# A change to a kernel

A Trainium2 kernel in Tile. Each change is traced through the code before it is run; then its result is given, and at the end why.

## The inputs

From the reference program:

~~~python
D_MODEL = 1024
BATCH = 1
SEQ = 256
DEPTH = 2
D_MIX = 1024
M_HEADS = 4
M_HEAD_DIM = 96
M_WIDTH = M_HEADS * M_HEAD_DIM
M_CHUNK = 128
CONV_WIDTH = 4
A_HEADS = 6
A_NOPE = 64
A_ROPE = 32
A_QK_DIM = A_NOPE + A_ROPE
A_V_DIM = 64
A_WIDTH = A_HEADS * A_V_DIM
A_Q_RANK = 256
A_KV_RANK = 128
ROPE_THETA = 10000.0
Q_BLOCK = 128
C_GROUPS = 4
C_GROUP_DIM = 64
C_WIDTH = C_GROUPS * C_GROUP_DIM
C_CHUNK = 128
IN_SIZES = (M_WIDTH, M_WIDTH, M_WIDTH, M_WIDTH, M_HEADS, M_HEADS,
            A_Q_RANK, A_KV_RANK, A_ROPE, C_WIDTH, C_WIDTH)
D_IN = 4 * M_WIDTH + 2 * M_HEADS + A_Q_RANK + A_KV_RANK + A_ROPE + 2 * C_WIDTH
N_GROUPS = 4
EXPERTS_PER_GROUP = 8
N_EXPERTS = N_GROUPS * EXPERTS_PER_GROUP
TOP_K = 2
D_EXPERT = 256
MOE_BLOCK = 256
EPS = 1e-6
DEPTH_2 = 1
HEAD_DIM = 64
N_HEADS_MOBA = 8
N_HEADS_SB = 8
WIDTH_MOBA = N_HEADS_MOBA * HEAD_DIM
WIDTH_SB = N_HEADS_SB * HEAD_DIM
MOBA_BLOCK = 256
MOBA_TOPK = 3
MOBA_Q_CHUNK = 16
SB_Q_BLOCK = 128
REL_BUCKETS = 32
def setup_inputs(seed=0):
    out = dict(first_inputs(seed))
    for name, value in second_inputs(seed + 1).items():
        if name != "x":
            out[name + "_2"] = value
    return out
def setup_inputs(seed=0):
    import zlib
    import numpy as np
    out = dict(_drawn_inputs(seed))
    spreads = {}
    factors = {'m_conv_b': 3.403,
     'a_q_norm': 4.251,
     'a_q_head_norm': 4.554,
     'a_k_head_norm': 3.703,
     'c_v_norm': 8.0,
     'mix_out_norm': 3.014,
     'ffn_norm': 2.776,
     'b_group': 7.808,
     'b_expert': 4.423,
     'norm_w_2': 8.0,
     'merge_gate_b_2': 41.656,
     'q_norm_w_2': 8.0,
     'k_norm_w_2': 8.0,
     'rel_bias_2': 5.98}
    for name, (base, spread) in spreads.items():
        noise = np.random.default_rng([zlib.crc32(name.encode()), seed]).standard_normal(out[name].shape)
        drawn = base * np.exp(spread * noise) if base else spread * noise
        out[name] = jnp.asarray(drawn.astype(out[name].dtype))
    for name, factor in factors.items():
        out[name] = (out[name] * factor).astype(out[name].dtype)
    return out
~~~

## The kernel

This version passes the check below. Parts that the changes do not touch are left out, as marked.

~~~python
import math
from contextlib import ExitStack
import numpy as np
import concourse.bass as bass
import concourse.tile as tile
from concourse import mybir
from concourse._compat import with_exitstack
F32 = mybir.dt.float32
F32R = mybir.dt.float32r
BF = mybir.dt.bfloat16
I32 = mybir.dt.int32
AF = mybir.ActivationFunctionType
OP = mybir.AluOpType
AX = mybir.AxisListType.X
PSUM = bass.MemoryType.PSUM
L = 2
D = 1024
NEG = -1e30
EPS = 1e-6
NE = 32
SLOTS = 64
LATE = 6
N8 = dict(w=5, hi=2, lo=2, h=2, a=6, b=3, y=1, x=1)
N2 = dict(a=2, b=3, c=5)
NPS = dict(acc=4, a=2, b=2)
EARLY = (6, 8, 10)
W_IN_CHUNKS = (256, 256, 256, 256, 200, 192, 192, 96, 256, 256, 256)
W_IN_OFF = [0]
for _c in W_IN_CHUNKS:
    W_IN_OFF.append(W_IN_OFF[-1] + _c)
VC = dict(attn=0, ffn=8, mix=16, conv_w=24, conv_b=56, gate=64, aq=66, akv=68, qh=69, kh=70, bs=71)
NVC = 75
RC = dict(qr=0, kr=32, cv=64, bias=320)
NRC = 356
ORDER2 = (0, 1, 2, 3, 4, 5, 8, 9, 10, 11, 12, 13, 6, 7, 14, 15, 16, 17, 18, 19, 20, 21, 22, 23)
CC = {}
_o = 0
for _n, _w in (("ident", 128), ("le", 128), ("iota", 64), ("desc8", 8), ("desc4", 4), ("neg_gt", 128),
               ("neg_lt", 128), ("neg_ge", 128), ("lt", 128), ("tri", 128), ("bucket", 384), ("freq", 16)):
    CC[_n] = (_o, _o + _w)
    _o += _w
NCC = _o
NKEEP = CC["neg_gt"][0]
V2 = dict(norm=0, gb=8, qn=24, kn=25, rel=26)
NV2 = 34
INV_FREQ = None
def consts_array():
    c = np.zeros((128, NCC), np.float32)
    def put(n, a):
        lo, hi = CC[n]
        c[:a.shape[0], lo:hi] = a
    p = np.arange(128)[:, None]
    f = np.arange(128)[None, :]
    put("ident", (p == f).astype(np.float32))
    put("neg_gt", np.where(p > f, NEG, 0).astype(np.float32))
    put("neg_lt", np.where(p < f, NEG, 0).astype(np.float32))
    put("neg_ge", np.where(p >= f, NEG, 0).astype(np.float32))
    put("le", (p <= f).astype(np.float32))
    put("lt", (p < f).astype(np.float32))
    put("tri", np.where(p >= f, -1, 0).astype(np.float32))
    m = np.arange(384)
    dist = 255 - m
    n = np.maximum(dist, 0)
    nf = np.maximum(n, 1).astype(np.float64)
    large = np.minimum(16 + (np.log(nf / 16) / math.log(8) * 16).astype(np.int64), 31)
    bucket = np.where(n < 16, n, large)
    oh = np.zeros((33, 384), np.float32)
    oh[bucket, m] = (dist >= 0)
    oh[32] = np.where(dist >= 0, 0, NEG)
    put("bucket", oh)
    put("iota", np.broadcast_to(np.arange(1, 65, dtype=np.float32), (128, 64)))
    put("desc8", np.broadcast_to(8 - np.arange(8, dtype=np.float32), (128, 8)))
    put("desc4", np.broadcast_to(4 - np.arange(4, dtype=np.float32), (128, 4)))
    e = np.arange(0, 32, 2, dtype=np.float32) / np.float32(32)
    inv = np.float32(1.0) / np.power(np.float32(10000.0), e).astype(np.float32)
    put("freq", np.broadcast_to(inv, (128, 16)))
    return c
@with_exitstack
def block_kernel(ctx: ExitStack, tc: tile.TileContext, A, out, dbg=None):
    nc = tc.nc
    cp = ctx.enter_context(tc.tile_pool(name="consts", bufs=1))
    bp = ctx.enter_context(tc.tile_pool(name="big", bufs=1))
    sp = ctx.enter_context(tc.tile_pool(name="small", bufs=2))
    pp = ctx.enter_context(tc.tile_pool(name="psum", bufs=4, space=PSUM))
    dp = ctx.enter_context(tc.tile_pool(name="dram", bufs=1, space=bass.MemoryType.DRAM))
    def shaped(v, shape):
        if len(shape) == 3:
            return v.rearrange("p (a b) -> p a b", a=shape[1])
        if len(shape) == 4:
            return v.rearrange("p (a b c) -> p a b c", a=shape[1], b=shape[2])
        return v
    def big(tag, shape, dt=F32, name="b8"):
        n = int(np.prod(shape[1:]))
        assert n <= 2048
        t = bp.tile([128, 2048], dt, name=name, tag=f"b8_{tag}", bufs=N8[tag])
        return shaped(t[:, :n], shape)
    def bigs(tag, *shapes):
        t = bp.tile([128, 2048], F32, name="b8", tag=f"b8_{tag}", bufs=N8[tag])
        o, r = 0, []
        for sh in shapes:
            n = int(np.prod(sh[1:]))
            r.append(shaped(t[:, o:o + n], sh))
            o += n
        assert o <= 2048
        return r
    def mid(tag, shape, dt=F32, name="m2"):
        n = int(np.prod(shape[1:]))
        assert n <= 512
        t = bp.tile([128, 512], dt, name=name, tag=f"m2_{tag}", bufs=N2[tag])
        return shaped(t[:, :n], shape)
    shared = dict(o1="kr", o2="krs", rest="ka_", t8="kb_", slot="krr", wg="cos_qr", lg="sin_qr", lb="cos_kr", ab="sin_kr")
    def small(shape, dt=F32, name="t", bufs=1):
        return sp.tile(shape, dt, name=name, tag=shared.get(name, name), bufs=bufs)
    def mm(tag):
        return pp.tile([128, 512], F32, name="mm", tag=f"ps_{tag}", bufs=NPS[tag])
    def acc():
        return mm("acc")
    queue, loaded, nxt, lent = [], {}, [0], [False]
    free = ["w"] * N8["w"]
    def late(key, tag):
        return tag in ("x", "hi", "lo") and key[2] >= NE - LATE
    def pump():
        while nxt[0] < len(queue):
            key, ap = queue[nxt[0]]
            fit = [t for t in free if t == "w" or key[0] == "e" and not late(key, t)]
            if not fit:
                break
            tag = max(fit, key=lambda t: t != "w")
            free.remove(tag)
            t = bp.tile([128, 2048], F32, name="w", tag=f"b8_{tag}", bufs=N8[tag])
            nc.sync.dma_start(t[:, :ap.shape[1]], ap)
            loaded[key] = t[:, :ap.shape[1]], tag
            nxt[0] += 1
    def reclaim():
        free[:] = [t for t in free if t == "w"]
        lent[0] = False
    def lend(tag, n):
        lent[0] = True
        free.extend([tag] * n)
        pump()
    def take(key):
        return loaded[key][0]
    def done(*keys):
        for k in keys:
            t = loaded.pop(k)[1]
            if t == "w" or lent[0]:
                free.append(t)
        pump()
    def following(l):
        if l < L:
            return ("in", l, 0), A["w_in"][l][:, :8 * W_IN_OFF[1]]
        return ("in2", ORDER2[0]), A["w_in_2"][ORDER2[0]]
    for l in range(L):
        ex = []
        for i in range(NE // 2 + 1):
            for c in range(2):
                ex.extend((("e", l, e, c), A["w_e"][l, e, c]) for e in range(2 * i, min(2 * i + 2, NE)))
            ex.extend((("e", l, e, 2), A["w_e"][l, e, 2]) for e in range(max(2 * i - 2, 0), 2 * i))
        for i in range(len(W_IN_CHUNKS)):
            a, b = W_IN_OFF[i], W_IN_OFF[i + 1]
            if l == 0 or i:
                queue.append((("in", l, i), A["w_in"][l][:, 8 * a:8 * b]))
            if i == 1:
                queue.append((("u", l), A["w_u"][l]))
            if i in EARLY:
                queue.append(ex.pop(0))
        queue.extend((("out", l, i), A["w_out"][l][:, i * 2048:(i + 1) * 2048]) for i in range(4))
        ex.insert(len(ex) - 4, following(l + 1))
        queue.extend(ex)
    for i in ORDER2[1:]:
        queue.append((("in2", i), A["w_in_2"][i]))
    for n in ("w_up_a", "w_up_b"):
        for i in range(2):
            queue.append(((n, i), A[n][i]))
    for i in range(4):
        queue.append((("out2", i), A["w_out_2"][i]))
    split_keys = [k for k, _ in queue if k[0] not in "eu"]
    def split(w):
        n = w.shape[1]
        hi = big("hi", [128, n], F32R, name="whi")
        lo = big("lo", [128, n], F32R, name="wlo")
        for s_ in (slice(0, n // 2), slice(n // 2, n)):
            nc.scalar.activation(hi[:, s_], w[:, s_], AF.Copy)
            nc.vector.tensor_sub(lo[:, s_], w[:, s_], hi[:, s_].bitcast(F32))
        return hi, lo
    def bc(ap, axis, n):
        sh = list(ap.shape)
        sh.insert(axis, n)
        return ap.unsqueeze(axis).to_broadcast(sh)
    eng_i = [0]
    def copy(o, i):
        eng_i[0] ^= 1
        if eng_i[0]:
            nc.scalar.activation(o, i, AF.Copy)
        else:
            nc.vector.tensor_copy(o, i)
    def copy_scaled(o, i, s):
        eng_i[0] ^= 1
        if eng_i[0]:
            nc.scalar.activation(o, i, AF.Identity, bias=0.0, scale=s)
        else:
            nc.vector.tensor_scalar(o, i, s, None, op0=OP.mult)
    tap_n = [0]
    def tap(name, ap):
        if dbg is not None and name in dbg:
            nc.sync.dma_start(dbg[name], ap)
    def load_row(l):
        t = small([128, NRC], name="row", bufs=1)
        (nc.scalar if l else nc.sync).dma_start(t, A["row"][l:l + 1, :].to_broadcast([128, NRC]))
        row.append(t)
    C = cp.tile([128, NKEEP], F32, name="C")
    nc.scalar.dma_start(C[:, :128], A["consts"][:, :128])
    x = big("x", [128, 2, D], name="x")
    for j in range(2):
        nc.sync.dma_start(x[:, j], A["x"][j * 128:(j + 1) * 128])
    vec = [cp.tile([128, NVC], F32, name=f"vec{l}") for l in range(L)]
    nc.scalar.dma_start(vec[0], A["vec"][0])
    C0 = big("b", [128, NCC - NKEEP], name="C0")
    pos_i = cp.tile([128, 2], I32, name="pos_i")
    pump()
    v2 = cp.tile([128, NV2], F32, name="v2")
    nc.sync.dma_start(C0, A["consts"][:, NKEEP:])
    nc.sync.dma_start(pos_i, A["pos"].rearrange("(j p) -> p j", p=128))
    row = []
    load_row(0)
    nc.sync.dma_start(C[:, 128:], A["consts"][:, 128:NKEEP])
    nc.sync.dma_start(vec[1], A["vec"][1])
    nc.sync.dma_start(v2, A["vec2"])
    def cc(n):
        a, b = CC[n]
        return C[:, a:b] if b <= NKEEP else C0[:, a - NKEEP:b - NKEEP]
    ident = cc("ident")
    bfc = {n: cp.tile([128, 128], BF, name=f"bf_{n}") for n in ("ident", "neg_gt", "neg_lt", "neg_ge", "lt")}
    ones = cp.tile([128, 1], F32, name="ones")
    nc.vector.memset(ones, 1.0)
    nident = cp.tile([128, 4], F32, name="nident")
    nc.vector.tensor_scalar(nident[96:100], ident[96:100, 96:100], -1.0, None, op0=OP.mult)
    ones_bf = cp.tile([128, 1], BF, name="ones_bf")
    nc.vector.memset(ones_bf, 1.0)
    def rsqrt(v):
        n = v.shape[1]
        y, t = small([128, 24], name="rs_y", bufs=2)[:, :n], small([128, 24], name="rs_t", bufs=2)[:, :n]
        nc.vector.tensor_scalar(y.bitcast(I32), v.bitcast(I32), -0.5, 1597463007.0, op0=OP.mult, op1=OP.add)
        for i in range(3):
            nc.vector.scalar_tensor_tensor(t, y, -0.5, y, op0=OP.mult, op1=OP.mult)
            nc.vector.tensor_mul(t, t, v)
            nc.vector.scalar_tensor_tensor(v if i == 2 else y, t, 1.5, y, op0=OP.add, op1=OP.mult)
    def rsq(v, scale=1.0, eps=EPS):
        nc.vector.tensor_scalar(v, v, scale, eps, op0=OP.mult, op1=OP.add)
        rsqrt(v)
    dwide = dp.tile([128, 8, 384], F32, name="dwide")
    def bias_lines():
        relx = cp.tile([33, 8], F32, name="relx")
        nc.vector.tensor_copy(relx[:32], v2[:32, V2["rel"]:V2["rel"] + 8])
        nc.vector.memset(relx[32:33], 1.0)
        ps = mm("b")
        nc.tensor.matmul(ps[:8, :384], relx, cc("bucket")[:33], start=True, stop=True)
        line = mid("b", [128, 384], name="line")[:8]
        nc.vector.tensor_copy(line, ps[:8, :384])
        dline = dp.tile([8, 384], F32, name="dline")
        nc.scalar.dma_start(dline, line)
        nc.scalar.dma_start(dwide, bass.AP(tensor=dline.tensor, offset=dline.offset, ap=[[0, 128], [384, 8], [1, 384]]))
    sinT = cp.tile([128, 2, 16], F32, name="sinT")
    cosT = cp.tile([128, 2, 16], F32, name="cosT")
    def rope_tables():
        posf = cp.tile([128, 2], F32, name="posf")
# ... lines 267 to 271 left out
        BIG = 1.5 * 2.0 ** 23
# ... lines 273 to 284 left out
    def warm(n):
        ps = mm("b")
        for _ in range(n):
            nc.tensor.matmul(ps, ones_bf.to_broadcast([128, 128]), ones_bf.to_broadcast([128, 512]), start=True, stop=True)
    def add_x(po, scale=None):
        for n in range(2):
            for j in range(2):
                xa = x[:, j, n * 512:(n + 1) * 512]
                if scale is None:
                    nc.vector.tensor_add(xa, xa, po[j][n])
                else:
                    nc.vector.scalar_tensor_tensor(xa, po[j][n], scale, xa, op0=OP.mult, op1=OP.add)
    def square(s4, j, n):
        junk = mid("a", [128, 512], name="junk")
        nc.scalar.activation(junk, x[:, j, n * 512:(n + 1) * 512], AF.Square, scale=1.0 / 32,
                             accum_out=s4[:, j, n:n + 1])
    def norm(s4):
        r = small([128, 2], name="rx", bufs=2)
        nc.vector.scalar_tensor_tensor(r, s4[:, :, 0], EPS, s4[:, :, 1], op0=OP.add, op1=OP.add)
        rsqrt(r)
        return r
    def norm_stats():
        s4 = small([128, 2, 2], name="ss4")
        for n in range(2):
            for j in range(2):
                square(s4, j, n)
        return norm(s4)
    def across(r):
        ps = mm("b")
        for j in range(2):
            nc.tensor.matmul(ps[:, j * 128:(j + 1) * 128], r[:, j:j + 1].to_broadcast([128, 128]), ident, start=True,
                             stop=True)
        rb = small([128, 256], name="rb", bufs=1)
        nc.vector.tensor_copy(rb, ps[:, :256])
        return rb
    def transpose_x(gain):
        hT, lT = big("h", [128, 8, 256], F32R, name="hT"), big("h", [128, 8, 256], F32R, name="lT")
        for k2 in range(4):
            ps = mm("ab"[k2 % 2]).rearrange("p (a b) -> p a b", a=2)
            for a in range(2):
                k = 2 * k2 + a
                for j in range(2):
                    nc.tensor.transpose(ps[:, a, j * 128:(j + 1) * 128], x[:, j, k * 128:(k + 1) * 128], ident)
                hilo(hT[:, k], lT[:, k], ps[:, a], gain[:, k:k + 1])
        return hT, lT
    def hilo(h, l, src, scale):
        nc.scalar.activation(h, src, AF.Identity, bias=0.0, scale=scale)
        nc.vector.scalar_tensor_tensor(l, src, scale, h.bitcast(F32), op0=OP.mult, op1=OP.subtract)
    def mm3(ps, st, mv, first, last):
        nc.tensor.matmul(ps, st[0], mv[0], start=first, stop=False)
        nc.tensor.matmul(ps, st[0], mv[1], start=False, stop=False)
        nc.tensor.matmul(ps, st[1], mv[0], start=False, stop=last)
    def chan(ps, hT, w, c0, n, na=2, K=8):
        for k in range(K):
            for a in range(na):
                mm3(ps[:n, a], [t[:, k, c0 + a * n:c0 + (a + 1) * n] for t in w], [t[:, k] for t in hT],
                    k == 0 and a == 0, k == K - 1 and a == na - 1)
    def tokm(ps, hT, w, n, K=8):
        for k in range(K):
            for j in range(2):
                mm3(ps[:, j], [t[:, k, j * 128:(j + 1) * 128] for t in hT], [t[:, k, :n] for t in w],
                    k == 0 and j == 0, k == K - 1 and j == 1)
    ready = {}
    def prepare(key):
        if key not in ready:
            ready[key] = split(take(key))
            done(key)
    def chunks(key, k):
        prepare(key)
        i = split_keys.index(key) + 1
        if i < len(split_keys) and split_keys[i] in loaded and split_keys[i][:2] == key[:2]:
            prepare(split_keys[i])
        return [t.rearrange("p (k c) -> p k c", k=k) for t in ready.pop(key)]
    def mixer(l):
        if l:
            load_row(l)
        V, R = vec[l], row[l]
        def vc(n, w=1, lo=0, hi=128):
            return V[lo:hi, VC[n]:VC[n] + w]
        def win(i):
            return chunks(("in", l, i), 8)
# ... lines 366 to 390 left out
        w0 = win(0)
        pq = acc().rearrange("p (a b) -> p a b", a=2)
        chan(pq, hT, w0, 0, 128)
        cg, sq = bigs("a", [128, 3, 256], [128, 3, 256])
# ... lines 395 to 397 left out
        w1 = win(1)
        pk = acc().rearrange("p (a b) -> p a b", a=2)
        chan(pk, hT, w1, 0, 128)
        nc.scalar.activation(cg[:, 2], pk[:, 0], AF.Identity, bias=0.0, scale=vc("akv"))
# ... lines 402 to 498 left out
        for h3 in range(2):
            hs = range(3 * h3, 3 * h3 + 3)
            P = big("a", [128, 3, 384], name="P")
# ... lines 502 to 524 left out
            PT = big("a", [128, 3, 384], name="PT")
# ... lines 526 to 532 left out
        for j in range(2):
            ps = mm("a")[:, :384].rearrange("p (a b) -> p a b", a=6)
            for h in range(6):
                PT = PTs[h // 3][:, h % 3]
# ... lines 537 to 554 left out
        for i in range(2):
            w = win(2 + i)
            ps = acc().rearrange("p (a b) -> p a b", a=2)
            tokm(ps, hT, w, 256)
            xs = mid("c", [128, 2, 256], name="gx")
# ... lines 560 to 591 left out
        for ci, tiles in ((4, ((1, 100), (5, 100))), (5, ((4, 96), (2, 96))), (6, ((6, 96), (3, 96))),
                          (7, ((7, 96),))):
            w = win(ci)
            ps = acc().rearrange("p (a b) -> p a b", a=2)
            chan(ps, hT, w, 0, tiles[0][1], len(tiles))
            for a, (t, n) in enumerate(tiles):
                nc.vector.tensor_mul(cx[:n, t], ps[:n, a], rb[:n])
        G = slice(96, 100)
# ... lines 600 to 664 left out
        for i in range(3):
            w = win(8 + i)
            ps = acc().rearrange("p (a b) -> p a b", a=2)
            tokm(ps, hT, w, 256)
            nv = 192 if i < 2 else 0
# ... lines 670 to 705 left out
        lend("a", N8["a"] - 1)
        po = [[acc() for n in range(2)] for j in range(2)]
        r_ = Router(l)
        lend("b", N8["b"] - 2)
        def product(i, j, n):
            mm3(po[j][n], [t[:, order[i], j * 128:(j + 1) * 128] for t in (yh, yl)],
                [t[:, i % 2, n * 512:(n + 1) * 512] for t in wo], i == 0, i == 7)
        for i, k in enumerate(order):
# ... lines 714 to 724 left out
        for j in range(2):
            for n in range(2):
                for i in (6, 7):
                    product(i, j, n)
                s_ = slice(n * 512, (n + 1) * 512)
                nc.vector.tensor_add(x[:, j, s_], x[:, j, s_], po[j][n])
                r_.tokens(j, n)
        tap(f"x_mix{l}", x)
        return r_.route()
    class Router:
        def __init__(self, l):
            self.l = l
            self.rw = mid("c", [128, 8, 36], name="rw")
            nc.scalar.dma_start(self.rw, A["w_r"][l].rearrange("p (k c) -> p k c", k=8))
            g = vec[l][:, VC["ffn"]:VC["ffn"] + 8]
            nc.vector.tensor_mul(self.rw, self.rw, bc(g, 2, 36))
            self.xT = big("a", [128, 8, 256], name="xT")
            self.xh = big("b", [128, 2, D], F32R, name="xh")
            self.xl = big("b", [128, 2, D], F32R, name="xl")
            self.s4 = small([128, 2, 2], name="ss4")
        def tokens(self, j, n):
# ... lines 746 to 757 left out
            if n:
                for k in range(8):
                    nc.tensor.matmul(self.pl[:, j * 36:(j + 1) * 36], self.xT[:, k, j * 128:(j + 1) * 128], self.rw[:, k],
                                     start=k == 0, stop=k == 7)
            xh, xl = (t[:, j, n * 512:(n + 1) * 512] for t in (self.xh, self.xl))
            nc.scalar.activation(xh, xa, AF.Copy)
            nc.vector.tensor_sub(xl, xa, xh.bitcast(F32))
        def route(self):
            l, xh, xl, pt = self.l, self.xh, self.xl, self.pl
            R = row[l]
            warm(22)
# ... lines 769 to 797 left out
            def experts_of_groups():
                yield from first(o1, e0, m8, desc8, 3)
                nc.vector.scalar_tensor_tensor(rest.rearrange("p j g i -> p j (g i)"), o1.rearrange("p j g i -> p j (g i)"),
                                               -3e38, lb[:, :, 4:36], op0=OP.mult, op1=OP.add)
                yield
                yield from first(o2, rest, m8, desc8, 3)
            chains = [experts_of_groups(), first(ohg, lb[:, :, 0:4], mg_, desc4, 2)]
            while chains:
                for c in list(chains):
                    try:
                        next(c)
                    except StopIteration:
                        chains.remove(c)
            gb_ = bc(ohg, 3, 8)
            nc.vector.tensor_mul(o1, o1, gb_)
            nc.vector.tensor_mul(o2, o2, gb_)
            a1, a2 = (t.rearrange("p j g i -> p j (g i)") for t in (o1, o2))
            ab = t1([128, 2, 32], "ab", BF)
            nc.vector.tensor_add(ab, a1, a2)
            pr = mm("b")
            nc.tensor.matmul(pr[:, 0:32], bfc["lt"], ab[:, 0], start=True, stop=True)
            nc.tensor.matmul(pr[:, 32:64], ones_bf.to_broadcast([128, 128]), ab[:, 0], start=True, stop=False)
            nc.tensor.matmul(pr[:, 32:64], bfc["lt"], ab[:, 1], start=False, stop=True)
            nc.tensor.matmul(pr[:, 64:96], ones_bf.to_broadcast([128, 128]), ab[:, 0], start=True, stop=False)
            nc.tensor.matmul(pr[:, 64:96], ones_bf.to_broadcast([128, 128]), ab[:, 1], start=False, stop=True)
            slot = t1([128, 2, 32], "slot")
            nc.vector.scalar_tensor_tensor(slot, pr[:, :64].rearrange("p (j e) -> p j e", j=2), 1.0, ab,
                                           op0=OP.add, op1=OP.mult)
            mc, mci = t1([128, 1], "mc"), t1([1, 1], "mci", I32)
            nc.vector.tensor_reduce(mc, pr[:, 64:96], AX, OP.max)
            nc.vector.tensor_copy(mci, mc[0:1])
            gm, gs, gp, m12, cf = (t1([128, 2], n) for n in ("gm", "gs", "gp", "m12", "cf"))
            gex, s12 = t1([128, 2, 4], "gex"), t1([128, 2, 2], "s12")
            nc.vector.tensor_reduce(gm, lg[:, :, 0:4], AX, OP.max)
            nc.vector.tensor_sub(gex, lg[:, :, 0:4], bc(gm, 2, 4))
            nc.scalar.activation(gex, gex, AF.Exp)
            nc.vector.tensor_reduce(gs, gex, AX, OP.add)
            nc.vector.tensor_mul(gex, gex, ohg)
            nc.vector.tensor_reduce(gp, gex, AX, OP.add)
            for i, t in enumerate((a1, a2)):
                t8 = small([128, 2, 32], name="t8", bufs=1)
                nc.vector.tensor_mul(t8, t, lg[:, :, 4:36])
                nc.vector.tensor_reduce(s12[:, :, i], t8, AX, OP.add)
            nc.vector.tensor_reduce(m12, s12, AX, OP.max)
            nc.vector.tensor_sub(s12, s12, bc(m12, 2, 2))
            nc.scalar.activation(s12, s12, AF.Exp)
            nc.vector.tensor_reduce(cf, s12, AX, OP.add)
            nc.vector.tensor_mul(cf, cf, gs)
            nc.vector.reciprocal(cf, cf)
            nc.vector.tensor_mul(cf, cf, gp)
            nc.vector.tensor_mul(s12, s12, bc(cf, 2, 2))
            nc.vector.tensor_mul(s12, s12, bc(r2, 2, 2))
            wg = t1([128, 2, 32], "wg")
            for j in range(2):
                nc.vector.tensor_scalar(wg[:, j], a1[:, j], s12[:, j, 0:1], None, op0=OP.mult)
                nc.vector.scalar_tensor_tensor(wg[:, j], a2[:, j], s12[:, j, 1:2], wg[:, j], op0=OP.mult, op1=OP.add)
            whl = t1([128, 2, NE // 2, 6], "whl", F32R)
            rb_ = bc(rh, 2, NE // 2)
            nc.gpsimd.tensor_copy(whl[:, :, :, 4], rb_)
            nc.gpsimd.tensor_tensor(whl[:, :, :, 5], rb_, whl[:, :, :, 4].bitcast(F32), op=OP.subtract)
            for j in range(2):
                w2 = wg[:, j].rearrange("p (i e) -> p i e", e=2)
                nc.vector.tensor_copy(whl[:, j, :, 0:4:2], w2)
                nc.vector.tensor_sub(whl[:, j, :, 1:4:2], w2, whl[:, j, :, 0:4:2].bitcast(F32))
            most = nc.values_load(mci[0:1, 0:1], min_val=0, max_val=256)
            lend("hi", N8["hi"])
            lend("lo", N8["lo"])
            lend("x", 1)
            return xh, xl, whl, slot, most
    def experts(l, xh, xl, whl, slot):
        nonlocal x
        g = vec[l][:, VC["ffn"]:VC["ffn"] + 8]
        po = [[acc() for n in range(2)] for j in range(2)]
        Ps, gts, hs = {}, {}, {}
        X = big("h", [128, 8, 256], name="X")
        yhl = big("h", [128, 2, 2, 512], F32R, name="yhl")
        def onehot(q):
            P = Ps[q] = mid("c", [128, 2, 256], F32R, name="P")
            for j in range(2):
                nc.vector.tensor_tensor(P[:, j].rearrange("p (e s) -> p e s", e=4), bc(cc("iota"), 1, 4),
                                        bc(slot[:, j, 4 * q:4 * q + 4], 2, SLOTS), op=OP.is_equal)
        def gates(q):
            P = Ps[q]
            pg = mm("a")
            for p in range(2):
                for j in range(2):
                    nc.tensor.matmul(pg[:, 6 * p:6 * p + 6], P[:, j, p * 128:(p + 1) * 128], whl[:, j, 2 * q + p],
                                     start=j == 0, stop=j == 1)
            gs4 = small([128, 2, 3, 2], name="gs4", bufs=2)
            nc.vector.tensor_copy(gs4, pg[:, :12].rearrange("p (q e i) -> p q e i", q=2, e=3))
            gt = gts[q] = small([128, 2, 2], name="gt2", bufs=2)
            for a in range(2):
                s_ = slice(64 * a, 64 * a + 64)
                v = gs4[s_, :, a:3:2 - a]
                nc.vector.tensor_tensor(gt[s_], v[:, :, :, 0], v[:, :, :, 1], op=OP.add)
        def gather(q, k2s=range(4)):
            P = Ps[q]
            for k2 in k2s:
                ps = mm("a").rearrange("p (a b) -> p a b", a=2)
                for a in range(2):
                    k = 2 * k2 + a
                    i = 0
                    for t in (xh, xl):
                        for j in range(2):
                            nc.tensor.matmul(ps[:, a], t[:, j, k * 128:(k + 1) * 128], P[:, j], start=i == 0,
                                             stop=i == 3)
                            i += 1
                    copy_scaled(X[:, k], ps[:, a], g[:, k:k + 1])
        def keys(i):
            return [[("e", l, 2 * i + a, c) for c in range(3)] for a in range(2)]
        def hidden(i, mid_way):
            q, p = divmod(i, 2)
            kk_ = keys(i)
            ph = mm("b")
            for k in range(8):
                for a in range(2):
                    nc.tensor.matmul(ph[64 * a:64 * a + 64], X[:, k, (2 * p + a) * 64:(2 * p + a + 1) * 64],
                                     take(kk_[a][k // 4])[:, (k % 4) * 512:(k % 4 + 1) * 512], start=k == 0, stop=k == 7)
                if k == 3:
                    done(kk_[0][0], kk_[1][0])
                    mid_way()
            done(kk_[0][1], kk_[1][1])
            th = mid("a", [128, 256], name="eth")
            nc.scalar.activation(th, ph[:, :256], AF.Tanh, scale=gts[q][:, p, 1:2])
            h = hs[i] = mid("b", [128, 256], name="eh")
            nc.vector.scalar_tensor_tensor(h, th, 1.0, ph[:, :256], op0=OP.add, op1=OP.mult)
            nc.vector.scalar_tensor_tensor(h, h, gts[q][:, p, 0:1], ph[:, 256:], op0=OP.mult, op1=OP.mult)
        def turn(i):
            q, p = divmod(i, 2)
            h = hs[i]
            pT = mm("a")
            for c in range(2):
                nc.tensor.transpose(pT[:, c * 128:(c + 1) * 128], h[:, c * 128:(c + 1) * 128], ident)
            for j in range(2):
                nc.tensor.transpose(pT[:, 256 + j * 128:256 + (j + 1) * 128],
                                    Ps[q][:, j, p * 128:(p + 1) * 128].bitcast(F32), ident)
            hT = mid("b", [128, 256], name="ehT")
            nc.scalar.activation(hT, pT[:, :256], AF.Copy)
            PT = mid("c", [128, 256], F32R, name="ePT")
            nc.scalar.activation(PT, pT[:, 256:], AF.Copy)
            hs[i] = hT, PT
        def outp(i, between):
            hT, PT = hs[i]
            kk_ = keys(i)
            for n in range(2):
                py = mm("ab"[n])
                for c in range(2):
                    for a in range(2):
                        nc.tensor.matmul(py[64 * a:64 * a + 64], hT[:, c * 128 + 64 * a:c * 128 + 64 * a + 64],
                                         take(kk_[a][2])[:, c * 1024 + n * 512:c * 1024 + (n + 1) * 512],
                                         start=c == 0, stop=c == 1)
                nc.scalar.activation(yhl[:, n, 0], py, AF.Copy)
                nc.vector.tensor_sub(yhl[:, n, 1], py, yhl[:, n, 0].bitcast(F32))
                between(n)
            done(kk_[0][2], kk_[1][2])
            combine(i, 0)
        def combine(i, n):
            PT = hs[i][1]
            for t in range(2):
                for j in range(2):
                    nc.tensor.matmul(po[j][n], PT[:, j * 128:(j + 1) * 128], yhl[:, n, t],
                                     start=i == 0 and t == 0, stop=i == 15 and t == 1)
        def prepare_four(q, n):
            gather(q, (2 * n, 2 * n + 1))
            if n:
                gates(q)
        onehot(0)
        prepare_four(0, 0)
        prepare_four(0, 1)
        for i in range(16):
            q, p = divmod(i, 2)
            if i == 14:
                x = big("x", [128, 2, D], name="x")
                for j in range(2):
                    nc.vector.tensor_add(x[:, j], xh[:, j].bitcast(F32), xl[:, j].bitcast(F32))
            def mid_way():
                if i > 1:
                    combine(i - 2, 1)
                if i:
                    turn(i - 1)
            hidden(i, mid_way)
            if i == 15:
                reclaim()
                prepare(following(l + 1)[0])
            if p == 0 and q < 7:
                onehot(q + 1)
            if i:
                outp(i - 1, (lambda n: prepare_four(q + 1, n)) if p and q < 7 else lambda n: None)
        combine(14, 1)
        turn(15)
        outp(15, lambda n: None)
        combine(15, 1)
        add_x(po)
    def overflow(l, xh, xl, whl, slot, most):
        g = vec[l][:, VC["ffn"]:VC["ffn"] + 8]
        with tc.If(most > SLOTS):
            pk = mid("c", [128, NE, 6], name="pk")
            nc.vector.tensor_copy(pk[:, :, 0:2], slot.rearrange("p j e -> p e j"))
            for i in range(2):
                nc.vector.tensor_copy(pk.rearrange("p (i e) c -> p i e c", e=2)[:, :, :, 2 + 2 * i:4 + 2 * i],
                                      whl[:, i, :, 0:4].rearrange("p i (e c) -> p i e c", e=2).bitcast(F32))
            per = dp.tile([NE, 128, 6], F32, name=f"per{l}")
            nc.sync.dma_start(per.rearrange("e p c -> p e c"), pk)
            with tc.For_i(0, NE, 1) as e:
                c6 = small([128, 6], name="c6", bufs=1)
                nc.sync.dma_start(c6, per[bass.ds(e, 1)].rearrange("e p c -> p (e c)"))
                wc = []
                for c in range(3):
                    t = big("a", [128, 2048], name="wx")
                    nc.sync.dma_start(t, A["w_e"][l, bass.ds(e, 1), c].rearrange("e p n -> p (e n)"))
                    wc.append(t)
                wr = small([128, 2, 4], F32R, name="c6r", bufs=1)
                nc.vector.tensor_copy(wr[:, :, 0:2], c6[:, 2:6].rearrange("p (j i) -> p j i", j=2))
                nc.vector.tensor_copy(wr[:, :, 2:4], whl[:, :, 0, 4:6].bitcast(F32))
                for _ in range(1, 256 // SLOTS):
                    nc.vector.tensor_scalar(c6[:, 0:2], c6[:, 0:2], -float(SLOTS), None, op0=OP.add)
                    P = mid("c", [128, 2, SLOTS], F32R, name="Px")
                    for j in range(2):
                        nc.vector.tensor_scalar(P[:, j], cc("iota"), c6[:, j:j + 1], None, op0=OP.is_equal)
                    pg = mm("a")
                    for j in range(2):
                        nc.tensor.matmul(pg[:SLOTS, 0:4], P[:, j], wr[:, j], start=j == 0, stop=j == 1)
                    gt = small([128, 6], name="gtx", bufs=1)[:SLOTS]
                    nc.vector.tensor_copy(gt[:, 0:4], pg[:SLOTS, 0:4])
                    nc.vector.tensor_add(gt[:, 4:6], gt[:, 0:4:2], gt[:, 1:4:2])
                    X = mid("b", [128, 8, SLOTS], name="Xx")
                    ps = shaped(mm("a"), [128, 8, SLOTS])
                    for k in range(8):
                        for i in range(4):
                            nc.tensor.matmul(ps[:, k], (xh, xl)[i // 2][:, i % 2, k * 128:(k + 1) * 128], P[:, i % 2],
                                             start=i == 0, stop=i == 3)
                    for k in range(8):
                        copy_scaled(X[:, k], ps[:, k], g[:, k:k + 1])
                    ph = mm("b")[:SLOTS]
                    for k in range(8):
                        nc.tensor.matmul(ph, X[:, k], wc[k // 4][:, (k % 4) * 512:(k % 4 + 1) * 512], start=k == 0,
                                         stop=k == 7)
                    h = mid("a", [128, 512], name="hx")[:SLOTS]
                    nc.scalar.activation(h[:, 256:], ph[:, :256], AF.Tanh, scale=gt[:, 5:6])
                    nc.vector.scalar_tensor_tensor(h[:, :256], h[:, 256:], 1.0, ph[:, :256], op0=OP.add, op1=OP.mult)
                    nc.vector.scalar_tensor_tensor(h[:, :256], h[:, :256], gt[:, 4:5], ph[:, 256:], op0=OP.mult,
                                                   op1=OP.mult)
                    pT = mm("a")
                    for c in range(2):
                        nc.tensor.transpose(pT[:, c * SLOTS:(c + 1) * SLOTS], h[:, c * 128:(c + 1) * 128],
                                            ident[:SLOTS, :SLOTS])
                        nc.tensor.transpose(pT[:SLOTS, 128 + c * 128:256 + c * 128], P[:, c].bitcast(F32), ident)
                    hT = mid("b", [128, 2 * SLOTS], name="hTx")
                    nc.scalar.activation(hT, pT[:, :2 * SLOTS], AF.Copy)
                    PT = mid("c", [128, 256], F32R, name="PTx")[:SLOTS]
                    nc.scalar.activation(PT, pT[:SLOTS, 128:384], AF.Copy)
                    yhl = big("y", [128, 2, 1024], F32R, name="yx")[:SLOTS]
                    for n in range(2):
                        py = mm("b")[:SLOTS]
                        for c in range(2):
                            nc.tensor.matmul(py, hT[:, c * SLOTS:(c + 1) * SLOTS],
                                             wc[2][:, c * 1024 + n * 512:c * 1024 + (n + 1) * 512], start=c == 0,
                                             stop=c == 1)
                        s_ = slice(n * 512, (n + 1) * 512)
                        nc.scalar.activation(yhl[:, 0, s_], py, AF.Copy)
                        nc.vector.tensor_sub(yhl[:, 1, s_], py, yhl[:, 0, s_].bitcast(F32))
                        for j in range(2):
                            po = acc()
                            for t in range(2):
                                nc.tensor.matmul(po, PT[:, j * 128:(j + 1) * 128], yhl[:, t, s_], start=t == 0,
                                                 stop=t == 1)
                            xa = x[:, j, s_]
                            nc.vector.tensor_add(xa, xa, po)
    def moe(l, xh, xl, whl, slot, most):
        experts(l, xh, xl, whl, slot)
        overflow(l, xh, xl, whl, slot, most)
        tap(f"x_moe{l}", x)
    def second():
        gain = v2[:, 0:8]
        hT = transpose_x(gain)
        r = norm_stats()
        rb = across(r)
        rb2 = bc(rb, 1, 2)
        bias = big("b", [128, 8, 256], name="bias")
        nc.scalar.dma_start(bias, bass.AP(tensor=dwide.tensor, offset=dwide.offset + 127,
                                          ap=[[8 * 384 - 1, 128], [384, 8], [1, 256]]))
        def win2(i):
            return chunks(("in2", i), 8)
        qs = small([128, 2], name="qs", bufs=1)
        nc.vector.tensor_scalar(qs[:, 0:1], v2[:, V2["qn"]:V2["qn"] + 1], 0.125, None, op0=OP.mult)
        nc.vector.tensor_copy(qs[:, 1:2], v2[:, V2["kn"]:V2["kn"] + 1])
        def tok512(i, dst):
            for c in range(2):
                w = win2(i + c)
                ps = acc().rearrange("p (a b) -> p a b", a=2)
                tokm(ps, hT, w, 256)
                for j in range(2):
                    copy_scaled(dst[:, j, c * 256:(c + 1) * 256], ps[:, j], r[:, j:j + 1])
        def normed(i, which):
            o = qk[:, which]
            t, sq_ = bigs("a", [128, 2, 512], [128, 2, 512])
            tok512(i, t)
            t16 = t.rearrange("p j (h c) -> p (j h) c", h=8)
            nc.scalar.activation(sq_, t, AF.Square)
            rn = small([128, 16], name="rn", bufs=2)
            nc.vector.tensor_reduce(rn, sq_.rearrange("p j (h c) -> p (j h) c", h=8), AX, OP.add)
            rsq(rn, 1.0 / 64)
            nc.vector.tensor_mul(t16, t16, bc(rn, 2, 64))
            for c2 in range(2):
                ps = mm("a").rearrange("p (a b) -> p a b", a=2)
                for a in range(2):
                    for j in range(2):
                        c = 2 * c2 + a
                        nc.tensor.transpose(ps[:, a, j * 128:(j + 1) * 128], t[:, j, c * 128:(c + 1) * 128], ident)
                copy_scaled(o[:, 2 * c2:2 * c2 + 2], ps, qs[:, which:which + 1])
            return o
        masks = mid("c", [128, 3, 128], name="masks")
        lo_, hi_ = CC["lt"][0], CC["tri"][1]
        nc.scalar.dma_start(masks[:, 0:2], A["consts"][:, lo_:hi_].rearrange("p (a b) -> p a b", a=2))
        nc.vector.memset(masks[:, 2], -1.0)
        lt, tri, negones = (masks[:, i] for i in range(3))
        def plain(i, dst, scale=1.0):
            for c in range(2):
                w = win2(i + c)
                ps = acc().rearrange("p (a b) -> p a b", a=2)
                chan(ps, hT, w, 0, 128)
                nc.vector.scalar_tensor_tensor(dst[:, 2 * c:2 * c + 2], ps, scale, rb2, op0=OP.mult, op1=OP.mult)
        qk = big("a", [128, 2, 1024], name="qk").rearrange("p i (c t) -> p i c t", c=4)
        qa = normed(0, 0)
        ka = normed(2, 1)
        va, vb = bigs("y", [128, 2, 512], [128, 2, 512])
        tok512(4, va)
        oa, ob = bigs("a", [128, 4, 256], [128, 4, 256])
        for h2 in range(4):
            po = mm("a")
            for a in range(2):
                h = 2 * h2 + a
                pr = slice(64 * a, 64 * a + 64)
                ps = mm("a")
                nc.tensor.matmul(ps[:, 0:128], qa[pr, h2, 0:128], ka[pr, h2, 0:128], start=True, stop=True)
                nc.tensor.matmul(ps[:, 128:384], qa[pr, h2, 128:256], ka[pr, h2], start=True, stop=True)
                S = mid("c", [128, 384], name="S2")
# ... lines 1135 to 1149 left out
                PT = mid("b", [128, 384], name="PT2")
                copy(PT, pt[:, :384])
                nc.tensor.matmul(po[pr, 0:256], va[:, 0, h * 64:(h + 1) * 64], PT[:, 0:256], start=True, stop=False)
                nc.tensor.matmul(po[pr, 128:256], va[:, 1, h * 64:(h + 1) * 64], PT[:, 256:384], start=False,
                                 stop=True)
            copy(oa[:, h2], po[:, :256])
        tap("oa", oa)
        qb, kb = bigs("b", [128, 4, 256], [128, 4, 256])
# ... lines 1158 to 1178 left out
        for h2 in range(4):
            po = mm("b")
            for a in range(2):
                h = 2 * h2 + a
# ... lines 1183 to 1193 left out
                nc.scalar.activation(wt, pe[:, :384], AF.Exp)
                nc.tensor.matmul(po[pr, 0:256], vb[:, 0, h * 64:(h + 1) * 64], wt[:, 0:256], start=True, stop=False)
                nc.tensor.matmul(po[pr, 128:256], vb[:, 1, h * 64:(h + 1) * 64], wt[:, 256:384], start=False,
                                 stop=True)
            copy(ob[:, h2], po[:, :256])
        tap("ob", ob)
        def silu_gate(i, o):
            ohl = big("b", [128, 2, 1024], F32R, name="ohl")
            oh, ol = (ohl[:, t].rearrange("p (c t) -> p c t", c=4) for t in range(2))
            for c in range(2):
                w = win2(i + c)
                ps = acc().rearrange("p (a b) -> p a b", a=2)
                chan(ps, hT, w, 0, 128)
                t = mid("a", [128, 2, 256], name="gt")
# ... lines 1208 to 1221 left out
        for c in range(8):
            w = win2(16 + c)
            ps = acc().rearrange("p (a b) -> p a b", a=2)
            chan(ps, hT, w, 0, 128)
            gt_ = gl[c // 4][:, 2 * (c % 4):2 * (c % 4) + 2]
# ... lines 1227 to 1231 left out
        for br, (o, name) in enumerate(((oa, "w_up_a"), (ob, "w_up_b"))):
            for half in range(2):
                w = chunks((name, half), 4)
                for c in range(2):
                    s_ = slice(4 * half + 2 * c, 4 * half + 2 * c + 2)
                    pu = acc().rearrange("p (a b) -> p a b", a=2)
                    chan(pu, o, w, 256 * c, 128, K=4)
                    t = gl[br][:, s_]
                    if br == 0:
                        nc.vector.scalar_tensor_tensor(yT[:, s_], t, 1.0, pu, op0=OP.add, op1=OP.mult)
                    else:
# ... lines 1243 to 1245 left out
                        nc.vector.tensor_sub(yl[:, s_], yT[:, s_], yh[:, s_].bitcast(F32))
        po = [[acc() for n in range(2)] for j in range(2)]
        for i in range(4):
            w = chunks(("out2", i), 2)
            def product(a, j, n):
                k = 2 * i + a
                mm3(po[j][n], [t[:, k, j * 128:(j + 1) * 128] for t in (yh, yl)],
                    [t[:, a, n * 512:(n + 1) * 512] for t in w], k == 0, k == 7)
            if i < 3:
# ... lines 1255 to 1258 left out
        for n in range(2):
            for j in range(2):
                for a in range(2):
                    product(a, j, n)
                xa = x[:, j, n * 512:(n + 1) * 512]
                nc.vector.scalar_tensor_tensor(xa, po[j][n], 0.5, xa, op0=OP.mult, op1=OP.add)
                nc.sync.dma_start(out[j * 128:(j + 1) * 128, n * 512:(n + 1) * 512], xa)
    for l in range(L):
        moe(l, *mixer(l))
    second()
def pack(I):
    f = lambda a: np.asarray(a)
    c = np.ascontiguousarray
    A = {"consts": consts_array()}
    A["x"] = c(f(I["x"])[0])
    A["pos"] = c(f(I["positions"])[0])
    def kp(w):
        return w.reshape(-1, 128, w.shape[1]).transpose(1, 0, 2)
# ... lines 1277 to 1288 left out
    W = np.empty((L, 128, 8 * 2472), np.float32)
    for l in range(L):
        wl = kp(w_in[l][:, cols])
        for i in range(len(W_IN_CHUNKS)):
            a, b = W_IN_OFF[i], W_IN_OFF[i + 1]
            W[l][:, 8 * a:8 * b] = wl[:, :, a:b].reshape(128, -1)
# ... lines 1295 to 1313 left out
        def put(n, a, lo=0):
            vec[l][lo:lo + a.shape[0], VC[n]:VC[n] + a.shape[1]] = a
# ... lines 1316 to 1333 left out
    v2[:, V2["qn"]] = np.tile(f(I["q_norm_w_2"])[0], 2)
    v2[:, V2["kn"]] = np.tile(f(I["k_norm_w_2"])[0], 2)
# ... lines 1336 to 1342 left out
def kernel(**inputs):
# ... lines 1344 to 1348 left out
    A = {n[3:]: nc.dram_tensor(n, a.shape, mybir.dt.from_np(a.dtype), kind="ExternalInput").ap()
         for n, a in arrays.items()}
    out = nc.dram_tensor("out", (256, D), F32, kind="ExternalOutput").ap()
# ... lines 1352 to 1356 left out
~~~

## The check

Each version is built for the chip and then run in the instruction-level simulator with its race detector on. The run must end, and the outputs must be finite and agree with the reference within bounds. A version can fail by a data race, a semaphore race, a deadlock, NaN or inf, wrong values, a read of memory that it has not written, or a refusal by the build. The simulator fills memory that was never written with NaN and refuses most reads of bytes that still belong to an earlier tile. Tile gives a tile its slot at its first write; tiles of one tag take their slots in the order in which the code first writes them, while other ready work may be reordered; a deadlock over slots is found when the kernel is built.

## Change 1, to the kernel above

~~~diff
--- before.py
+++ after.py
@@ -19,7 +19,7 @@
 EPS = 1e-6
 NE = 32
 SLOTS = 64
-LATE = 6
+LATE = 8
 N8 = dict(w=5, hi=2, lo=2, h=2, a=6, b=3, y=1, x=1)
 N2 = dict(a=2, b=3, c=5)
 NPS = dict(acc=4, a=2, b=2)
@@ -165,7 +165,7 @@
             if i in EARLY:
                 queue.append(ex.pop(0))
         queue.extend((("out", l, i), A["w_out"][l][:, i * 2048:(i + 1) * 2048]) for i in range(4))
-        ex.insert(len(ex) - 4, following(l + 1))
+        ex.insert(len(ex) - 8, following(l + 1))
         queue.extend(ex)
     for i in ORDER2[1:]:
         queue.append((("in2", i), A["w_in_2"][i]))
@@ -976,7 +976,7 @@
                 if i:
                     turn(i - 1)
             hidden(i, mid_way)
-            if i == 15:
+            if i == 99:
                 reclaim()
                 prepare(following(l + 1)[0])
             if p == 0 and q < 7:
@@ -1066,6 +1066,7 @@
     def moe(l, xh, xl, whl, slot, most):
         experts(l, xh, xl, whl, slot)
         overflow(l, xh, xl, whl, slot, most)
+        tc.no_sync_barrier()
         tap(f"x_moe{l}", x)
     def second():
         gain = v2[:, 0:8]
~~~

### Trace

1. The hunks, in order.
   - `LATE = 8`: expert chunks with e >= 24 (was 26) may not use tags x, hi, lo.
   - `following(l + 1)` moves to 8 places before the end of `ex`: one queue entry, tag b8_w.
   - `if i == 99`: in `for i in range(16)` it is never true, so `reclaim()` and the early `prepare(following(l + 1)[0])` are removed. This touches `free`, `lent`, and the hi/lo tags.
   - `tc.no_sync_barrier()` after `overflow`: touches no buffer.

2. LATE. Does x at i == 14 still find its slot? `late` only narrows the tags, to e >= 24. At i = 14 the pair is experts 28 and 29, so every chunk that could sit in x belongs to e < 24 and is consumed before then. Closed by `return tag in ("x", "hi", "lo") and key[2] >= NE - LATE`.

3. Moved `following`. It fits only `t == "w"` and holds one of 5 w slots from then on. The 8 expert chunks behind it can use 4 w slots and the lent a and b slots. They are consumed in issue order or nearly so, so nothing is starved in layer 0.

4. Missing `prepare`. In layer 1, `win(0)` calls `chunks(("in", 1, 0), 8)`, whose `prepare(key)` makes the split if `ready` lacks it. For `second`, `win2(0)` does the same. hi and lo get a writer before the read, so this part closes.

5. Missing `reclaim`. What is in `free` when layer 0 ends? Lent during layer 0: `lend("a", 5)`, `lend("b", 1)`, `lend("hi", 2)`, `lend("lo", 2)`, `lend("x", 1)`, 11 entries that are not w. Every expert chunk passes through `done`, and `if t == "w" or lent[0]: free.append(t)` returns its tag. `lent[0]` remains True and nothing filters `free`. So all 11 tags are still there when the layer 1 mixer is written.

6. Can anything use them in layer 1 before the experts? "in", "u" and "out" keys take only w. Expert keys take any tag, and `max(fit, key=lambda t: t != "w")` prefers one that is not w. Layer 1's queue has three EARLY expert chunks after in 6, in 8 and in 10, then out 0 to 3, then the rest of `ex`. The early chunks are experts 0 and 1, not late, so they go to leftover tags even though hi, lo, a and x belong to the mixer.

7. First trips: the early chunks take three of the 11, in whatever order `done` appended them. If one takes x (bufs=1), its DMA waits for the live x. Which tag comes first depends on the order of releases, so this alone is not needed for a finding.

8. Later trip: `win(9)` splits in 10 ahead of `win(10)`, and `done` pumps. The w tag has 5 slots; by then all "in" chunks are taken, so even if the "u" chunk were still held, 4 slots admit out 0, 1, 2 and 3. The uses of "u" and the loop that builds `wo` are in lines left out, but the queue order is printed. Nothing then stops `pump`: the following entries are experts of low index, and it issues them into every remaining leftover tag, among them both hi and both lo entries. With the early chunks, all 11 are used before any "out" weight is split.

9. Slots: tag b8_hi has `bufs=N8["hi"]`, that is 2. Two expert chunks now come before the out 0 split in code order on that tag, and likewise on b8_lo. A slot goes out in that order. The chunks are released only by their matmuls in `hidden` or `outp` of `experts(1, ...)`. `big("hi", ..., name="whi")` for out 0 therefore waits for layer 1's experts.

10. Does an edge break this? The experts need X from `xh`, `xl` and P from `slot`, which come from `r_.route()`. That follows `product`, whose moving operand `wo` is the split of the out chunks. The split waits for the experts, and the experts wait for the split: a cycle on every schedule. Tag a is worse still: `lend("a", 5)` comes again on top.

11. The barrier. The Trainium skill does not say what `no_sync_barrier` does; nothing printed suggests it frees a slot, and the tiles in question have readers after it.

12. Weighing. No unwritten read or arithmetic change was found; the narrowed LATE and the moved entry close. The certain fault is the leftover lent tags: layer 1 expert weights occupy both hi and both lo slots that the "out" splits need first. The forecast is a slot deadlock, found when the kernel is built, before any value is computed.

Verdict before the run: it deadlocks (chance of passing: 5 in 100).

### Result

The version deadlocked.

~~~text
DeadlockException: Deadlock detected!
Tile w_4647 (needed by I-4648, InstDMACopy from kernel.py::131) is waiting for a slot of tag 'b8_x' of pool 'big' (bufs=1); all of that tag's slots are held by x_3123.
Tile w_4191 (needed by I-4192, InstDMACopy from kernel.py::131) is waiting for a slot of tag 'b8_w' of pool 'big' (bufs=5); all of that tag's slots are held by w_3715, w_3723, w_3784, w_3893, w_4122.
Tile whi_4185 (needed by I-4187, InstActivation from kernel.py::183) is waiting for a slot of tag 'b8_hi' of pool 'big' (bufs=2); all of that tag's slots are held by w_3786, w_4124.
Tile yh_4873 (needed by I-4901, InstActivation from kernel.py::331) is waiting for a slot of tag 'b8_h' of pool 'big' (bufs=2); all of that tag's slots are held by hT_3619, lT_3620.
Tile mm_4990 (needed by I-4991, InstMatmult from kernel.py::716) is waiting for a slot of tag 'ps_a' of pool 'psum' (bufs=2); all of that tag's slots are held by mm_4898, mm_4948.
Tile w_4663 (needed by I-4664, InstDMACopy from kernel.py::131) is waiting for a slot of tag 'b8_y' of pool 'big' (bufs=1); all of that tag's slots are held by y_3981.
Tile w_4875 (needed by I-4876, InstDMACopy from kernel.py::131) is waiting for a slot of tag 'b8_a' of pool 'big' (bufs=6); all of that tag's slots are held by w_4649, w_4651, w_4653, w_4655, w_4657, w_4659.
If the tiles on a line above must be live at the same time, raise bufs= for their tag or give some of them another tag.
  line 1353, in kernel: with _tile.TileContext(nc) as tc:
~~~

## Trying a fix

Steps 5 to 9 found this fault. In the message, whi_4185 waits for b8_hi (bufs=2), held by loads w_3786 and w_4124; w_4647 waits for b8_x, held by x_3123. A repair must run `reclaim()` at `i == 15`, without restoring the early `prepare`.

~~~diff
--- before.py
+++ after.py
@@ -977,7 +977,6 @@
                     turn(i - 1)
             hidden(i, mid_way)
-            if i == 99:
+            if i == 15:
                 reclaim()
-                prepare(following(l + 1)[0])
             if p == 0 and q < 7:
                 onehot(q + 1)
~~~

`reclaim()` drops the lent tags from `free`, and `lent[0]` False makes the last `done` calls return only w. Early expert chunks then take w alone, so hi, lo, a and x stay with the mixer. The next first chunk stays in its w slot until `win(0)` splits it; the other four w slots admit in 1, u, in 2 and in 3, the state layer 0 starts from. The barrier remains the unknown, but loads before it wait only on earlier readers, so a pass is likely. Chance of passing: 88 in 100.

The patched version passed the check.

The run confirms that `reclaim()` at `i == 15` is enough; the patched version was not run on a chip. The words "A repair must" were too strict: the run does not show that this place is the only one that works. The patch cures the fault for the check. The later split in `win(0)`, the moved queue entry, `LATE = 8` and the barrier all stay; of the change, only the switched-off `reclaim()` is given up. No run tested the barrier or the moved entry alone.

## Why change 1 failed

Slots of one tag go out in the order in which the code first writes their tiles, so a prefetch may borrow a slot only if everything that its release depends on can still get the slots of that tag that it needs. `reclaim()` at `i == 15` kept to this: it cut `free` to its w entries and cleared `lent[0]` before the next mixer was written.

On a chip. The build stops while the instructions are being ordered, so no program exists and nothing reaches a chip.

The trace in hindsight. The forecast before the run was right, and by the real cause; steps 9 and 10 decided it in substance.

Step 5 is false in "11 entries that are not w". The printed calls for a, b, hi, lo and x do total 5 + 1 + 2 + 2 + 1 = 11, but the message shows `w_4663`, a tile that `pump` makes, waiting for b8_y, so y was lent too, in a line left out. "All 11 tags" and "all 11 are used" in steps 5 and 8 inherit this.

Step 8's order of loads and step 9's count for b8_lo rested partly on left-out lines; the message confirms both hi slots held, and names no lo slot. Steps 8, 9, 10 and 12 also likely place the block too late. `w_4191`, made after the split `whi_4185`, was given the tag b8_w, while x seems to have been still free for `w_4647`; an expert chunk would have preferred x, so the queue had likely not reached the experts behind the out chunks, and the blocked split is likely that of an "in" chunk, not out 0. Its two hi slots then went to early expert chunks, so the first trips of step 7 were already enough.

The patched version passed with `reclaim()` back and the early `prepare` still gone, which bears out step 4 and the choice of step 5 as the fault.

To carry over. When a change disables a call that takes lent slots back, follow the free list into the next layer: prefetches may fill slots that earlier work in the same dependency chain must have first.
